# A change to a kernel

A Trainium2 kernel in Tile. Each change is traced through the code before it is run; then its result is given, and at the end why.

## The inputs

From the reference program:

~~~python
D_MODEL = 1024
BATCH = 1
SEQ = 512
DEPTH = 2
GRID_W = 64
CTX_LEN = 256
NORM_EPS = 1e-6
ROPE_BASE = 10000.0
Q_BLOCK = 128
MLA_HEADS = 6
MLA_Q_RANK = 256
MLA_KV_RANK = 128
MLA_NOPE = 64
MLA_ROPE = 32
MLA_V = 64
MLA_WIDTH = MLA_HEADS * MLA_V
MLA_SCALE = (MLA_NOPE + MLA_ROPE) ** -0.5
SWA_HEADS = 6
SWA_KV_HEADS = 2
SWA_REP = SWA_HEADS // SWA_KV_HEADS
SWA_HEAD_DIM = 64
SWA_WINDOW = 128
SWA_WIDTH = SWA_HEADS * SWA_HEAD_DIM
SWA_SCALE = SWA_HEAD_DIM ** -0.5
CONV_CH = 256
CONV_K = 3
MIX_WIDTH = MLA_WIDTH + SWA_WIDTH + CONV_CH
IN_SPLITS = (MLA_Q_RANK, MLA_KV_RANK, MLA_ROPE, SWA_WIDTH, SWA_KV_HEADS * SWA_HEAD_DIM, SWA_KV_HEADS * SWA_HEAD_DIM, CONV_CH, CONV_CH, CONV_CH)
IN_WIDTH = sum(IN_SPLITS)
N_EXPERTS = 16
EXPERT_FF = 512
EC_CAPACITY_FACTOR = 2
N_MOD = 6
kernel_name = 'hybrid_mla_swa_conv_ec_moe_dit'
_drawn_inputs = setup_inputs
def setup_inputs(seed: int = 0) -> dict:
    key = jax.random.key(seed)
    ks = jax.random.split(key, 21)
    f32 = jnp.float32
    D = D_MODEL
    def nrm(k, shape, scale):
        return jax.random.normal(k, shape, f32) * scale
    def gain(k, shape):
        return 1.0 + 0.02 * jax.random.normal(k, shape, f32)
    return {
        'x': nrm(ks[0], (BATCH, SEQ, D), 1.0),
        'c': nrm(ks[1], (BATCH, D), 1.0),
        'ctx': nrm(ks[2], (BATCH, CTX_LEN, D), 1.0),
        'c_ctx': nrm(ks[3], (D,), 1.0),
        'ada_w': nrm(ks[4], (DEPTH, D, N_MOD * D), 0.5 * D ** -0.5),
        'ada_b': nrm(ks[5], (DEPTH, N_MOD * D), 0.02),
        'norm1_g': gain(ks[6], (DEPTH, D)),
        'w_in': nrm(ks[7], (DEPTH, D, IN_WIDTH), D ** -0.5),
        'mla_q_norm_g': gain(ks[8], (DEPTH, MLA_Q_RANK)),
        'mla_w_uq': nrm(ks[9], (DEPTH, MLA_Q_RANK, MLA_HEADS * (MLA_NOPE + MLA_ROPE)), MLA_Q_RANK ** -0.5),
        'mla_kv_norm_g': gain(ks[10], (DEPTH, MLA_KV_RANK)),
        'mla_w_ukv': nrm(ks[11], (DEPTH, MLA_KV_RANK, MLA_HEADS * (MLA_NOPE + MLA_V)), MLA_KV_RANK ** -0.5),
        'swa_sink': nrm(ks[12], (DEPTH, SWA_HEADS), 0.5),
        'conv_w': nrm(ks[13], (DEPTH, CONV_K, CONV_CH), CONV_K ** -0.5),
        'w_o': nrm(ks[14], (DEPTH, MIX_WIDTH, D), MIX_WIDTH ** -0.5),
        'norm2_g': gain(ks[15], (DEPTH, D)),
        'router_w': nrm(ks[16], (DEPTH, D, N_EXPERTS), D ** -0.5),
        'exp_w_gate': nrm(ks[17], (DEPTH, N_EXPERTS, D, EXPERT_FF), D ** -0.5),
        'exp_w_up': nrm(ks[18], (DEPTH, N_EXPERTS, D, EXPERT_FF), D ** -0.5),
        'exp_w_down': nrm(ks[19], (DEPTH, N_EXPERTS, EXPERT_FF, D), EXPERT_FF ** -0.5),
        'final_norm_g': gain(ks[20], (D,)),
    }
def setup_inputs(seed=0):
    import zlib
    import numpy as np
    out = dict(_drawn_inputs(seed))
    spreads = {}
    factors = {'norm1_g': 5.315,
     'mla_q_norm_g': 26.76,
     'mla_kv_norm_g': 30.87,
     'swa_sink': 8.0,
     'norm2_g': 6.0,
     'final_norm_g': 8.874}
    for name, (base, spread) in spreads.items():
        noise = np.random.default_rng([zlib.crc32(name.encode()), seed]).standard_normal(out[name].shape)
        drawn = base * np.exp(spread * noise) if base else spread * noise
        out[name] = __import__('jax').numpy.asarray(drawn.astype(out[name].dtype))
    for name, factor in factors.items():
        out[name] = (out[name] * factor).astype(out[name].dtype)
    return out
~~~

## The kernel

This version passes the check below. Parts that the changes do not touch are left out, as marked.

~~~python
import math
from contextlib import ExitStack
import concourse.bass as bass
import concourse.tile as tile
from concourse import mybir
from concourse._compat import with_exitstack
from concourse.masks import make_identity
F32 = mybir.dt.float32
F32R = mybir.dt.float32r
I32 = mybir.dt.int32
U32 = mybir.dt.uint32
AF = mybir.ActivationFunctionType
OP = mybir.AluOpType
AX = mybir.AxisListType
PSUM = bass.MemoryType.PSUM
DRAM = bass.MemoryType.DRAM
D = 1024
KD = D // 128
NL, NCX = 512, 256
NT = NL + NCX
TB = NT // 128
CB = NCX // 128
DEPTH = 2
NE = 16
FF = 512
CAPL, CAPC = 64, 32
EPS = 1e-6
MLA_SCALE = 96 ** -0.5
SWA_SCALE = 64 ** -0.5
BIG = -1e30
NWIN = 15
RING_0 = 6
RING_A = 3
RING_B = (3, 9)
RING_D = (8, 7)
AHEAD = 2
PB = 5
PTB = 3
@with_exitstack
def hybrid_kernel(ctx: ExitStack, tc: tile.TileContext, a, out):
    nc = tc.nc
    V, S, G, PE, Q = nc.vector, nc.scalar, nc.gpsimd, nc.tensor, nc.sync
    def early(n):
        def wrap(f):
            def g(*args, **kw):
                with tc.high_priority(n):
                    return f(*args, **kw)
            return g
        return wrap
    def mm(o, l, r, start, stop):
        PE.matmul(o, l, r, start=start, stop=stop, skip_group_check=True)
    def pool(es, name, bufs=1, **kw):
        return es.enter_context(tc.tile_pool(name=name, bufs=bufs, reuse_waits="tile", **kw))
    const = pool(ctx, "const")
    ringa = pool(ctx, "ringa", RING_A)
    cycle = [ringa] * RING_A
    small = pool(ctx, "small", 4)
    mods = pool(ctx, "mods")
    PS = {}
    def psum(es, **kw):
        for tag, (n, bufs) in kw.items():
            PS[tag] = (pool(es, f"ps{tag}", bufs, space=PSUM), n, tag)
    dram = pool(ctx, "dram", space=DRAM)
    def slot(shape):
        cycle.append(cycle.pop(0))
        return cycle[-1].tile(shape, F32, name="slot", tag="slot")
    def more_slots(es, name, n, before, **kw):
        p = pool(es, name, n, **kw)
        at = len(cycle) - before
        cycle[at:at] = [p] * n
        return p
    def fewer_slots(p):
        cycle[:] = [c for c in cycle if c is not p]
    def psn(tag):
        p, n, tag = PS[tag]
        return p.tile([128, n], F32, name=tag, tag=tag)
    def ps_mm():
        return psn("mm")
    def ps_tp():
        return psn("tp")
    def ps_sc():
        return psn("sc")
    def bcast(src, off, parts, n):
        return bass.AP(tensor=src.tensor, offset=src.offset + off, ap=[[0, parts], [1, n]])
    ident = const.tile([128, 128], F32, name="ident")
    make_identity(nc, ident)
    ones = const.tile([128, 1], F32, name="ones")
    V.memset(ones, 1.0)
    mhalf = const.tile([128, 16], F32, name="mhalf")
    V.memset(mhalf, -0.5)
    cT = const.tile([128, KD, 2], F32, name="cT")
    Q.dma_start(cT, a["cc"])
    par = const.tile([128, DEPTH, 27], F32, name="par")
    sink = const.tile([128, DEPTH, 6], F32, name="sink")
    sT = const.tile([128, KD, 32], F32, name="sT")
    V.memset(sT, 0.0)
    S.activation(sT[:, :, 0:2], cT, AF.Silu)
    rw = const.tile([128, DEPTH, KD, NE], F32, name="rw")
    def late_consts():
        Q.dma_start(rw, a["router_w"].rearrange("l (k p) n -> p l k n", p=128))
        Q.dma_start(sink, bass.AP(tensor=a["swa_sink"].tensor, offset=a["swa_sink"].offset,
                                  ap=[[0, 128], [6, DEPTH], [1, 6]]))
        V.tensor_scalar(sink, sink, -1.0, None, op0=OP.mult)
    @early(-400)
    def parts(x, out, hi=None, sub=V):
        (hi or V.tensor_copy)(out[0], x)
        sub.tensor_tensor(out[1], x, out[0].bitcast(F32), op=OP.subtract)
    def rstd_of(ssq, n, inv):
        t = small.tile([128, 16], F32, name="rs_t")
        r = small.tile([128, 16], F32, name="rs_r")
        V.tensor_scalar(t[:, :n], ssq, inv, EPS, op0=OP.mult, op1=OP.add)
        G.tensor_tensor(r[:, :n], t[:, :n], mhalf[:, :n], op=OP.pow)
        return r
    modrow = [dram.tile([2, 6 * D], F32, name=f"modrow{li}") for li in range(DEPTH)]
    tabx = [dram.tile([NT if li == 0 else NL, D], F32, name=f"tabx{li}") for li in range(DEPTH)]
    acc = dram.tile([NT, D], F32, name="acc")
    class Ada:
        def __init__(self, li):
            self.li = li
            self.modT = mods.tile([128, 12, 4, 2], F32, name=f"modT{li}")
        def vec(self, v):
            return self.modT[:, 2 * v:2 * v + 2].rearrange("p n c r -> p (n c) r")
        def scale_of(self, name, v, g):
            t = mods.tile([128, KD, 2], F32, name=f"{name}_{self.li}")
            V.scalar_tensor_tensor(t, self.vec(v), 1.0, g[:, :, None].to_broadcast([128, KD, 2]),
                                   op0=OP.add, op1=OP.mult)
            return t
        def chunk(self, b, k):
            with tc.high_priority(-10 if self.li + b else 0):
                self.chunk_at(b, k)
        def chunk_at(self, b, k):
            if k == 0:
                self.ps = psn("ada")
            w = slot([128, 2048])
            Q.dma_start(w, a["ada_w"][self.li, k * 128:(k + 1) * 128, b * 2048:(b + 1) * 2048])
            if k == 4:
                self.mrow = PS["mrow"].tile([128, 512], F32, name="mrow", bufs=1)
                Q.dma_start(self.mrow, a["ada_b"][self.li, b])
            for q in range(4):
                mm(self.ps[32 * q:32 * q + 32, :512], sT[:, k, :], w[:, q * 512:(q + 1) * 512], k == 0, k == KD - 1)
# ... lines 141 to 156 left out
        def router(self):
            li = self.li
            self.rw, self.rb = [], []
            for r in range(2 if li == 0 else 1):
                wr = mods.tile([128, KD, NE], F32, name=f"wr{r}")
                V.tensor_tensor(wr, rw[:, li], self.a2[:, :, r:r + 1].to_broadcast([128, KD, NE]), op=OP.mult)
                self.rw.append(wr)
                ps = ps_tp()
                for k in range(KD):
                    mm(ps[:, :NE], self.b2[:, k, r:r + 1].to_broadcast([128, 128]), rw[:, li, k, :],
                       k == 0, k == KD - 1)
                rb = mods.tile([128, NE], F32, name=f"rb{r}")
                V.tensor_copy(rb, ps[:, :NE])
                self.rb.append(rb)
        def steps(self, banks):
            for b in banks:
                for k in range(0, KD, 2):
                    yield lambda k=k, b=b: (self.chunk(b, k), self.chunk(b, k + 1))
                yield lambda b=b: self.finish(b)
    def run(main, fill=(), start=0):
        main, fill = list(main), list(fill)
        done = 0
        for i, f in enumerate(main):
            f()
            want = len(fill) * max(0, i + 1 - start) // max(1, len(main) - start)
            while done < want:
                fill[done]()
                done += 1
    xres = ctx.enter_context(ExitStack())
    X = {}
    def layer(li, ada):
        upd = li == 0
        t0 = 0 if upd else NCX
        es = ExitStack()
# ... lines 191 to 196 left out
        def fill_a():
            if upd:
                ada.append(Ada(1))
                yield from m.steps([2])
                yield from ada[1].steps([0, 1, 2])
            for hf, i in ((0, 0), (0, 1), (1, 0)):
                yield lambda hf=hf, i=i: load_wo(hf, i)
        mixp = pool(es, f"mixa{li}")
        mixes = [None, [mixp.tile([128, 2, NT - t0], F32R, name=f"mixa{i}") for i in range(2)]]
        def M(blk, c0, c1):
            return [t[:, blk % 6, c0 - t0:c1 - t0] for t in mixes[blk // 6]]
        wraw, wo = {}, {}
        def load_wo(hf, i):
            wraw[hf, i] = slot([128, 4, 512])
            Q.dma_start(wraw[hf, i], a["wo"][li, hf, i])
        es_o = ExitStack()
        wq = {}
        def small_weights():
            wq["uq"] = outs.tile([128, 2, 6, 128], F32, name="wuq") if upd else slot([128, 2, 6, 128])
            wq["ukv"] = outs.tile([128, 768], F32, name="wukv") if upd else slot([128, 768])
            Q.dma_start(wq["uq"], a["wuq"][li])
            Q.dma_start(wq["ukv"], a["wukv"][li])
        with ExitStack() as es2:
            hin = pool(es2, f"hin{li}")
            PS["mrow"] = hin
            hT = [hin.tile([128, KD, NT], F32R, name=f"hT{i}") for i in range(2)]
            cosS = hin.tile([128, NL], F32, name="cosS")
            sinS = hin.tile([128, NL], F32, name="sinS")
            def tmp(n, name):
                return hin.tile([128, n], F32, name=name, tag="tmp", bufs=6 if upd else 5, padded_shape=[128, D])
# ... lines 227 to 241 left out
            def norm(tb, junk):
                src = xt[tb]
                if not upd:
                    src = X["xc"][tb] if tb < CB else X["xl"][tb - CB]
                sq = small.tile([128, 1], F32, name="ssq")
                S.activation(junk, src.rearrange("p (a b) -> p a b", a=2), AF.Square, accum_out=sq)
                r = rstd_of(sq, 1, 1.0 / D)
                V.tensor_scalar(xt[tb], src, r[:, 0:1], None, op0=OP.mult)
# ... lines 250 to 252 left out
            ropM = outs.tile([128, NL], F32, name="ropM")
            krl, krc = ropM[0:32, :], ropM[32:64, :NCX]
            cqg = outs.tile([128, 2, NT - t0], F32, name="cqg")
            ckvn = outs.tile([128, NT], F32, name="ckvn")
            mk = outs.tile([128, 640], F32, name="mk")
            qst = [outs.tile([128, NT - t0], F32R, name=f"qst{h}") for h in range(6)]
            kst = [[outs.tile([128, NT], F32R, name=f"kst{g}{i}") for i in range(2)] for g in range(2)]
            vs = outs.tile([128, TB, 128], F32, name="vs")
            with tc.high_priority(400):
                run(mod0[-1:])
            def hcols(r, c0, c1, k):
                ps = ps_tp()
                for c in range(c0, c1, 128):
                    PE.transpose(ps[:, c - c0:c - c0 + 128], xt[c // 128][:, k * 128:(k + 1) * 128], ident)
                t = hin.tile([128, NL], F32, name="ht", bufs=2)[:, :c1 - c0]
                S.activation(t, ps[:, :c1 - c0], AF.Identity, bias=m.b1[:, k, r:r + 1], scale=m.a1[:, k, r:r + 1])
                parts(t, [h[:, k, c0:c1] for h in hT], S.copy if r else None)
            W = {}
            def win(i, sub=V):
                if i // 2 not in W:
                    n = min(2, NWIN - i // 2 * 2)
                    W[i // 2] = slot([128, n, KD, 128])
                    Q.dma_start(W[i // 2], a["win"][li, :, i // 2 * 2:i // 2 * 2 + n])
                w = W[i // 2][:, i % 2]
                o = [hin.tile([128, KD, 128], F32R, name=f"w{j}", bufs=2) for j in range(2)]
                parts(w, o, S.copy, sub)
                return o
# ... lines 280 to 293 left out
            def proj_k(ps, w, k, c0, c1):
                for j, (p, q) in enumerate(((0, 0), (0, 1), (1, 0))):
                    mm(ps[:, :c1 - c0], w[p][:, k, :], hT[q][:, k, c0:c1], k + j == 0, k == KD - 1 and j == 2)
            first = {}
            def ctx_sums():
                def start():
                    S.copy(X["yc"][0][64:128], X["y"][64:128])
                    V.tensor_tensor(X["yc"][1][64:128], X["y"][64:128], X["yc"][0][64:128].bitcast(F32), op=OP.subtract)
                def piece(tb, hf):
                    ps, cs = psn("ada"), slice(hf * 512, hf * 512 + 512)
                    for i, y in enumerate(X["yc"]):
                        mm(ps, X["pl"][64:128, tb * 128:(tb + 1) * 128], y[64:128, cs], i == 0, i == 1)
                    x = X["xc"][tb][:, cs]
                    V.tensor_tensor(x, x, ps, op=OP.add)
                def end():
                    for tb in range(CB):
                        norm(tb, tmp(D, "junk").rearrange("p (a b) -> p a b", a=2))
# ... lines 311 to 347 left out
            def do_cq(i):
                pl, pc = proj(i, upd)
                S.activation(sqq[i][:, NCX:], pl, AF.Square)
                V.tensor_scalar(cqg[:, i, NCX - t0:], pl, par[:, li, 16 + i:17 + i], None, op0=OP.mult)
                if upd:
                    S.activation(sqq[i][:, :NCX], pc[:, :NCX], AF.Square)
                    V.tensor_scalar(cqg[:, i, :NCX], pc[:, :NCX], par[:, li, 16 + i:17 + i], None, op0=OP.mult)
            def do_ckv():
                pl, pc = proj(2, True)
                for p, c0, c1 in ((pl, NCX, NT), (pc, 0, NCX)):
                    S.activation(sqq[2][:, c0:c1], p[:, :c1 - c0], AF.Square)
                    V.tensor_scalar(ckvn[:, c0:c1], p[:, :c1 - c0], par[:, li, 18:19], None, op0=OP.mult)
            def do_kr():
                Q.dma_start(ropM[64:128], a["ropM"])
                pl, pc = proj(3, True)
                S.copy(krc, pc[64:96, :NCX])
                tr = tmp(NL, "tr")
                V.tensor_tensor(tr[0:32], pl[96:128, :], ropM[96:128], op=OP.mult)
                V.tensor_tensor(krl, pl[64:96, :], ropM[64:96], op=OP.mult)
                V.tensor_tensor(krl, krl, tr[0:32], op=OP.add)
            def do_stats():
# ... lines 369 to 379 left out
                m.rq = small.tile([128, 16], F32, name="rq")
                V.tensor_scalar(m.rq[:, tq:TB], rstd_of(ps[:, tq:TB], TB - tq, 1.0 / 256)[:, :TB - tq], MLA_SCALE, None,
                                op0=OP.mult)
            def do_norms():
                for c0, c1 in ((NCX, NT), (0, NCX)):
                    for rs, xs in ((m.rk, [ckvn]), (m.rq, [cqg[:, i] for i in range(2)] if upd or c0 else [])):
                        ps = ps_tp()
                        for tb in range(c0 // 128, c1 // 128) if xs else ():
                            PE.transpose(ps[:, tb * 128 - c0:tb * 128 - c0 + 128],
                                         rs[:, tb:tb + 1].to_broadcast([128, 128]), ident)
                        for x in xs:
                            o = 0 if rs is m.rk else t0
                            x = x[:, c0 - o:c1 - o]
                            V.tensor_tensor(x, x, ps[:, :c1 - c0], op=OP.mult)
            pend = []
            def roped(p, dst):
                x = tmp(NL, "rx")
                S.copy(x, p)
                t = tmp(NL, "rt")
                for i in range(4):
                    own, other = [slice(32 * j, 32 * j + 32) for j in (i, i ^ 1)]
                    V.tensor_tensor(t[own], p[other], sinS[other], op=OP.mult)
                G.tensor_tensor(x, x, cosS, op=OP.mult)
                V.tensor_tensor(x, x, t, op=OP.add)
                dst(x, NCX, NT)
            def flush():
                while pend:
                    pend.pop(0)()
            def put_q(j):
                def put(x, c0, c1):
                    for s in range(2):
                        q = qst[3 * s + j][:, c0 - t0:c1 - t0]
                        own, other = slice(64 * s, 64 * s + 64), slice(64 - 64 * s, 128 - 64 * s)
                        S.copy(q[own], x[own])
                        V.tensor_tensor(q[other], x[own], q[own].bitcast(F32), op=OP.subtract)
                return put
            def put_k(x, c0, c1):
                for g in range(2):
                    own, other = slice(64 * g, 64 * g + 64), slice(64 - 64 * g, 128 - 64 * g)
                    hi, lo = [k[:, c0:c1] for k in kst[g]]
                    S.copy(hi[own], x[own])
                    S.copy(hi[other], x[own])
                    V.tensor_tensor(lo[own], x[own], hi[own].bitcast(F32), op=OP.subtract)
                    V.tensor_copy(lo[other], lo[own].bitcast(F32))
            def do_k():
                Q.dma_start(mk, a["mask"])
                Q.dma_start(cosS, a["cosS"])
                Q.dma_start(sinS, a["sinS"])
                pl, pc = proj(4, True)
                put_k(pc[:, :NCX], 0, NCX)
                roped(pl, put_k)
            def do_q(j):
                pl, pc = proj(5 + j, upd)
                flush()
                if upd:
                    put_q(j)(pc[:, :NCX], 0, NCX)
                roped(pl, put_q(j))
# ... lines 437 to 442 left out
                def later():
                    for t0 in range(0, TB, 4):
                        n = min(4, TB - t0)
                        ps = ps_tp()
                        for i in range(n):
                            PE.transpose(ps[:, i * 128:(i + 1) * 128], t[:, (t0 + i) * 128:(t0 + i + 1) * 128], ident)
                        V.tensor_copy(vs[:, t0:t0 + n].rearrange("p a b -> p (a b)"), ps[:, :n * 128])
# ... lines 450 to 452 left out
            Z = {}
            def do_c(i):
                z = Z["z", i] = tmp(NT + 3, "z")
                for c in (0, NCX + 1, NT + 2):
                    G.memset(z[:, c:c + 1], 0.0)
                pl, pc = proj(9 + i, upd)
                flush()
                S.copy(z[:, lz], pl)
                if upd:
                    S.copy(z[:, cz], pc[:, :NCX])
            def do_u(i):
                z = Z["z", i]
                y = Z["y", i] = tmp(NT + 3, "y")
                pl, pc = proj(11 + i, upd)
                V.tensor_tensor(z[:, lz], z[:, lz], pl, op=OP.mult)
                if upd:
                    V.tensor_tensor(z[:, cz], z[:, cz], pc[:, :NCX], op=OP.mult)
                cw = [par[:, li, 19 + 2 * t + i:20 + 2 * t + i] for t in range(3)]
                V.tensor_scalar(y[:, s0:NT + 2], z[:, s0:NT + 2], cw[1], None, op0=OP.mult)
                for t in (0, 2):
                    V.scalar_tensor_tensor(y[:, s0:NT + 2], z[:, s0 - 1 + t:NT + 1 + t], cw[t], y[:, s0:NT + 2],
                                           op0=OP.mult, op1=OP.add)
            def do_b(i):
                y = Z["y", i]
                pl, pc = proj(13 + i, upd)
                V.tensor_tensor(y[:, lz], y[:, lz], pl, op=OP.mult)
                parts(y[:, lz], M(6 + i, NCX, NT), S.copy)
                if upd:
                    V.tensor_tensor(y[:, cz], y[:, cz], pc[:, :NCX], op=OP.mult)
                    parts(y[:, cz], M(6 + i, 0, NCX), S.copy)
# ... lines 483 to 493 left out
        mixes[0] = [mixbp.tile([128, 6, NT - t0], F32R, name=f"mixb{i}") for i in range(2)]
# ... lines 495 to 498 left out
        with ExitStack() as es2:
# ... lines 500 to 502 left out
            kt = [[at.tile([128, NT], F32R, name=f"kt{s}{i}") for i in range(2)] for s in range(2)]
            def keys_setup():
                for s in range(2):
                    for kr, c0, c1 in ((krl, NCX, NT), (krc, 0, NCX)):
                        hi, lo = [k[64:96, c0:c1] for k in kt[s]]
                        S.copy(hi, kr)
                        if s == 0:
                            tr = at.tile([128, NL], F32, name="tr", bufs=2)[64:96, :c1 - c0]
                            S.copy(tr, kr)
                            V.tensor_tensor(lo, tr, hi.bitcast(F32), op=OP.subtract)
                        else:
                            S.copy(lo, kt[0][1][64:96, c0:c1].bitcast(F32))
            va = at.tile([128, TB, 384], F32, name="va")
            def do_va():
                for tb in range(TB):
                    ps = ps_tp()
                    mm(ps[:, :384], ckvn[:, tb * 128:(tb + 1) * 128], wukv[:, 384:], True, True)
                    if tb % 2:
                        S.copy(va[:, tb, :], ps[:, :384])
                    else:
                        V.tensor_copy(va[:, tb, :], ps[:, :384])
            qh = [None, None]
            def prep(hp):
                def queries(s):
                    qh[s] = [at.tile([128, NT - t0], F32R, name=f"qh{s}{i}") for i in range(2)]
# ... lines 528 to 535 left out
                    t1, t2 = [at.tile([128, NL], F32, name="tr", bufs=2) for _ in range(2)]
# ... lines 537 to 543 left out
                def keys():
                    ps = ps_sc()
                    for c0, c1 in ((0, 512), (512, NT)):
                        mm(ps[:, c0:c1], wukv[:, hp * 128:(hp + 1) * 128], ckvn[:, c0:c1], True, True)
                    for s in range(2):
                        parts(ps[64 * s:64 * s + 64, :NT], [k[0:64] for k in kt[s]], S.copy)
                return [lambda: queries(0), keys, lambda: queries(1)]
            O = {}
            class Unit:
                def __init__(self, kind, n, tb):
                    self.kind, self.n, self.tb = kind, n, tb
                    self.lat = tb >= CB
                    if kind == "mla":
                        self.kbs = list(range(TB if self.lat else CB))
                    else:
                        self.kbs = [0, 1]
                        if self.lat:
                            self.kbs = list(range(max(CB, tb - 1), tb + 1)) + [0, 1] + list(range(tb + 1, min(TB, tb + 2)))
                    self.p, self.pt = [], []
                def scores(self):
# ... lines 564 to 572 left out
                    i = 0
                    while i < len(kbs):
                        j = i + 1
                        while j < len(kbs) and j % 4 and kbs[j] == kbs[j - 1] + 1:
                            j += 1
                        for b, (lq, key) in enumerate(pairs):
                            mm(sc[:, i * 128:j * 128], lq, key[:, kbs[i] * 128:(kbs[j - 1] + 1) * 128],
                               b == 0, b == len(pairs) - 1)
                        i = j
                    mx = small.tile([128, 1], F32, name="mx")
                    sm = small.tile([128, 1], F32, name="sm")
                    p = at.tile([128, NT], F32, name="p", tag="p", bufs=PB)
# ... lines 585 to 587 left out
                    else:
                        h = 3 * s + self.n
                        sk = sink[:, li, h:h + 1]
                        mask = mk[:, 128:128 + n] if tb == CB or not self.lat else mk[:, :n]
                        G.tensor_copy(p[:, n:n + 1], sk)
                        V.tensor_tensor_reduce(p[:, :n], sc[:, :n], mask, -SWA_SCALE, sk, OP.add, OP.min, mx)
                        S.activation(p[:, :n + 1], p[:, :n + 1], AF.Exp, bias=mx, scale=-1.0, accum_out=sm)
                    V.reciprocal(sm, sm)
                    (G if s and self.kind == "mla" else V).tensor_scalar(p[:, :n], p[:, :n], sm, None, op0=OP.mult)
                    self.p.append(p)
                def transpose(self):
                    p, nb = self.p[len(self.pt)], len(self.kbs)
                    pt = at.tile([128, TB, 128], F32, name="pt", bufs=PTB)
                    for b0 in range(0, nb, 4):
                        n = min(4, nb - b0)
                        ps = ps_tp()
                        for b in range(n):
                            PE.transpose(ps[:, b * 128:(b + 1) * 128], p[:, (b0 + b) * 128:(b0 + b + 1) * 128], ident)
                        o = pt[:, b0:b0 + n, :].rearrange("p a b -> p (a b)")
                        if b0 == 0:
                            S.copy(o, ps[:, :n * 128])
                        else:
                            V.tensor_copy(o, ps[:, :n * 128])
                    self.pt.append(pt)
                def values(self):
                    tb, kbs, pts = self.tb, self.kbs, self.pt
# ... lines 614 to 619 left out
                    for b, kb in enumerate(kbs):
                        for s in range(2):
                            if self.kind == "mla":
                                v = va[:, kb, (2 * self.n + s) * 64:(2 * self.n + s) * 64 + 64]
                            else:
                                v = vs[:, kb, 64 * s:64 * s + 64]
                            mm(o[64 * s:64 * s + 64, :], v, pts[s][:, b, :], b == 0, b == len(kbs) - 1)
                    if tb == last:
                        blk = self.n if self.kind == "mla" else 3 + self.n
                        parts(O[self.lat][:, :c0 + 128], M(blk, first * 128, (last + 1) * 128), S.copy)
            units, between = [], {}
            for n in range(3):
                for kind in ("swa", "mla"):
                    if kind == "swa":
                        at0 = len(units) + (2 if n else 1)
                        for i, f in enumerate(prep(n)):
                            between.setdefault(at0 + (i if upd else min(i, 1)), []).append(f)
                        if n == 0:
                            between.setdefault(2, []).append(keys_setup)
                            between.setdefault(at0 + 2, []).append(do_va)
                    units += [Unit(kind, n, tb) for tb in ([0, 2, 3, 1, 4, 5] if upd else [2, 3, 4, 5])]
            steps = []
            for i in range(len(units) + AHEAD):
                steps += between.get(i, [])
                new = units[i:i + 1]
# ... lines 645 to 650 left out
        esp.close()
        if not upd:
            X["xces"].close()
        psum(esp, mm=(512, 3), tp=(512, 3), lg=(512, 1))
        if upd:
            xp = pool(xres, "xl", side="right")
            X["xl"] = [xp.tile([128, D], F32, name=f"xl{i}") for i in range(4)]
            X["xces"] = ExitStack()
            xp = pool(X["xces"], "xc", side="right")
            X["xc"] = [xp.tile([128, D], F32, name=f"xc{i}") for i in range(2)]
            X["y"] = xp.tile([128, D], F32, name="y1")
            X["yc"] = [xp.tile([128, D], F32R, name=f"yc{i}") for i in range(2)]
            X["pl"] = xp.tile([128, NCX], F32R, name="pl1")
            for n, src in (("xl", "x"), ("xc", "ctx")):
                for i, t in enumerate(X[n]):
                    Q.dma_start(t, a[src][i * 128:(i + 1) * 128, :])
        es_b = ExitStack()
        ringb = more_slots(es_b, f"ringb{li}", RING_B[li], 3, side="right")
        load_wo(1, 1)
        wgus, wds = {}, {}
        @early(-30)
        def load_gu(e, q=Q):
            wgu = wgus[e] = []
            for w in ("exp_w_gate", "exp_w_up"):
                ws = []
                for k in range(0, KD, 4):
                    t = slot([128, 4, FF])
                    q.dma_start(t, a[w][li, e, k // 4])
                    ws += [t[:, i] for i in range(4)]
                wgu.append(ws)
        def load_d(e, q=Q):
            wd = wds[e] = []
            for k in range(0, 4, 2):
                t = slot([128, 2, D])
                q.dma_start(t, a["exp_w_down"][li, e, k // 2])
                wd += [t[:, 0], t[:, 1]]
        es_r = ExitStack()
        rt = pool(es_r, f"rt{li}", side="right")
        streams = ([2, 3, 4, 5], [0, 1]) if upd else ([2, 3, 4, 5],)
        g1 = []
        for r in range(len(streams)):
            t = rt.tile([128, D], F32, name=f"g1_{r}")
            Q.dma_start(t, bcast(modrow[li], r * 6 * D + 2 * D, 128, D))
            g1.append(t)
        es_w = ExitStack()
        wop = pool(es_w, f"wop{li}", 8, side="right")
        aff = []
        for r, grp in enumerate(streams):
            t = rt.tile([48, len(grp) * 64], F32, name=f"affT{r}")
            G.memset(t, 0.0)
            aff.append(t)
        sq2 = rt.tile([128, TB, 2], F32, name="sq2")
        lgp = rt.tile([128, TB, NE], F32, name="lgp")
        rss = {}
        def xrow(tb):
            return X["xc"][tb] if tb < CB else X["xl"][tb - CB]
        @early(200)
        def split_wo(hf, blk):
            o = [wop.tile([128, 512], F32R, name=f"wo{j}") for j in range(2)]
            parts(wraw[hf, blk // 4][:, blk % 4], o, S.copy)
            wo[blk] = o
        def wo_half(tb, hf, before=None, after=None, fill=()):
            r = 0 if tb >= CB else 1
            ps = ps_mm()
            for blk in range(8):
                if before:
                    before(blk)
                ma, mb = M(blk, tb * 128, (tb + 1) * 128)
                wa, wb = wo[blk]
# ... lines 720 to 723 left out
                if fill and blk in (2, 4, 7):
                    fill.pop(0)()
            t = rt.tile([128, 512], F32, name="t", bufs=2 if upd else 1)
            xh = xrow(tb)[:, hf * 512:(hf + 1) * 512]
# ... lines 728 to 730 left out
            if hf:
                sq = small.tile([128, 1], F32, name="ssq")
                V.tensor_tensor(sq, sq2[:, tb, 0:1], sq2[:, tb, 1:2], op=OP.add)
                rss[tb] = rstd_of(sq, 1, 1.0 / D)
        def route_half(tb, hf):
            r = 0 if tb >= CB else 1
            x = xrow(tb)
            xT = rt.tile([128, 4, 128], F32, name="xT", bufs=2)
            lg = small.tile([128, NE], F32, name="lg")
            def columns():
                ps = ps_tp()
                for k in range(4):
                    PE.transpose(ps[:, k * 128:(k + 1) * 128], x[:, (4 * hf + k) * 128:(4 * hf + k + 1) * 128], ident)
                S.copy(xT.rearrange("p a b -> p (a b)"), ps)
            def logits():
# ... lines 746 to 754 left out
                mx = small.tile([128, 1], F32, name="mx")
                V.tensor_reduce(mx, lg, axis=AX.X, op=OP.max, negate=True)
                sm = small.tile([128, 1], F32, name="sm")
                S.activation(lg, lg, AF.Exp, bias=mx, scale=1.0, accum_out=sm)
                V.reciprocal(sm, sm)
                V.tensor_scalar(lg, lg, sm, None, op0=OP.mult)
                xn = rt.tile([128, D], F32, name="xn", bufs=2)
                S.activation(xn, x, AF.Identity, scale=rs)
# ... lines 763 to 766 left out
            def place():
                if hf == 0:
                    return
                h, i = divmod(tb - CB, 2) if r == 0 else (tb, 0)
                ps = ps_tp()
                PE.transpose(ps[:NE, :128], lg, ident)
                V.tensor_copy(aff[r][32 * h:32 * h + NE, i * 128:(i + 1) * 128], ps[:NE, :128])
# ... lines 774 to 776 left out
        gidx = mods.tile([128, NE], I32, name="gidx")
        gw, slots = [], []
        class Choice:
            def __init__(self, r):
                self.r, self.c = r, 0
                self.val = rt.tile([48, caps[r]], F32, name=f"val{r}")
                self.idx = rt.tile([48, caps[r]], U32, name=f"idx{r}")
                self.a = [aff[r], rt.tile([48, 4 * caps[r]], F32, name=f"affb{r}")]
            def rounds(self, n):
                last = None
                for i in range(n):
                    c, (a0, a1) = self.c, self.a
# ... lines 789 to 797 left out
            def finish(self):
                r, cap, np_ = self.r, caps[self.r], nparts[self.r]
                rows = 128 // np_
                v0, v1 = self.val[0:NE], rt.tile([NE, cap], F32, name="mgv")
                V.tensor_copy(v1, self.val[32:48, ::-1])
                lt = rt.tile([NE, 2, 128], F32, name="lt")
                i0, i1, ge = [rt.tile([NE, cap], F32, name=f"mg{i}") for i in range(3)]
                def wide(x):
                    return x[:, None, :].to_broadcast([NE, np_, cap])
                V.tensor_scalar(i0, self.idx[0:NE], -4.0 * cap, None, op0=OP.add)
                V.tensor_copy(i1, self.idx[32:48, ::-1])
                V.tensor_tensor(ge, v0, v1, op=OP.is_ge)
                V.tensor_tensor(i0, i0, i1, op=OP.subtract)
                V.tensor_tensor(i0, i0, ge, op=OP.mult)
                lw = [lt[:, i].rearrange("p (q c) -> p q c", q=np_) for i in range(2)]
                V.scalar_tensor_tensor(lw[0], wide(i1), 4.0 * cap, wide(i0), op0=OP.add, op1=OP.add)
                V.tensor_tensor(lw[1], wide(v0), wide(v1), op=OP.max)
                ps = ps_tp()
                for i in range(2):
                    PE.transpose(ps[:, i * NE:(i + 1) * NE], lt[:, i, :], ident[:NE, :NE])
                if r == 1:
                    V.tensor_scalar(gidx[64:96], ps[64:96, :NE], float(NL), None, op0=OP.add)
                    st = mods.tile([128, NE // np_], F32, name=f"st{r}")
                    for q in range(np_):
                        V.tensor_copy(st[q * rows:(q + 1) * rows, :], ps[q * rows:(q + 1) * rows, q:NE:np_])
                else:
                    if upd:
# ... lines 825 to 828 left out
                    st = mods.tile([128, NE], F32, name=f"st{r}")
                    V.tensor_copy(st, ps[:, :NE])
                slots.append(st)
                w = mods.tile([128, NE], F32, name=f"gw{r}")
                V.tensor_copy(w, ps[:, NE:2 * NE])
                gw.append(w)
        m.router()
        ch = [Choice(r) for r in range(len(streams))]
        tbs = [tb for grp in streams for tb in grp]
        load_gu(0)
        load_d(0)
        if not upd:
            load_gu(1)
        steps = []
        for hf in range(2):
            for n, tb in enumerate(tbs):
                last = n == len(tbs) - 1
                wo_half(tb, hf, (lambda blk: split_wo(0, blk)) if hf + n == 0 else None,
                        (lambda blk: split_wo(1, blk)) if hf == 0 and last else None, steps)
                steps = route_half(tb, hf)
                if hf and tb < CB:
                    ch[0].rounds(4)
        es_w.close()
        es_m.close()
        es.close()
        es_d = ExitStack()
        ringd = more_slots(es_d, f"ringd{li}", RING_D[li], len(cycle))
        steps[0]()
        steps[1]()
        if upd:
            ch[0].finish()
            steps[2]()
            ch[1].rounds(4)
        else:
            steps[2]()
            ch[0].rounds(8)
# ... lines 865 to 868 left out
        psum(es_x, mm=(512, 2), tp=(512, 3), cb=(512, 3))
        ex = pool(es_x, f"ex{li}", 2, side="right")
        tok = ex.tile([128, NL], F32, name="tok", bufs=1)
        G.iota(tok, pattern=[[1, NL]], base=0, channel_multiplier=0, allow_small_or_imprecise_dtypes=True)
        g2 = [ex.tile([128, 512], F32, name="g2l", bufs=1)]
        for h in range(2):
            Q.dma_start(g2[0][64 * h:64 * h + 64, :], bcast(modrow[li], 5 * D + h * 512, 64, 512))
        if upd:
            g2.append(ex.tile([128, 256], F32, name="g2c", bufs=1))
# ... lines 878 to 880 left out
        def gather(e):
            if not upd and e % 2:
                return
            xg = xgs[e] = ex.tile([ng, D], F32, name="xg", bufs=1)
            c = e if upd else e // 2
            G.indirect_dma_start(out=xg, out_offset=None, in_=tabx[li],
                                 in_offset=bass.IndirectOffsetOnAxis(ap=gidx[:ng, c:c + 1], axis=0))
        def columns(e):
            if not upd and e % 2:
                xgTs[e] = xgTs[e - 1]
                return
            xg = xgs[e]
            xgT = xgTs[e] = ex.tile([128, KD, ng], F32, name="xgT", bufs=1)
# ... lines 894 to 904 left out
        def busy(n):
            ps = ps_tp()
            for i in range(n):
                PE.transpose(ps[:, i % 4 * 128:i % 4 * 128 + 128], ident, ident)
        hids, hTs = {}, {}
        def gate_up(e, r):
            xgT, wgu = xgTs[e], wgus[e]
            ps = ps_mm()
            if r == 0:
                n = FF
                c0 = 0 if upd else (e % 2) * CAPL
                for k in range(KD):
                    for s in range(2):
                        mm(ps[64 * s:64 * s + 64, :], xgT[:, k, c0:c0 + CAPL], wgu[s][k], k == 0, k == KD - 1)
            else:
                n = FF // 2
                for k in range(KD):
                    for q in range(4):
                        mm(ps[32 * q:32 * q + 32, :n], xgT[:, k, CAPL:],
                           wgu[q // 2][k][:, (q % 2) * n:(q % 2 + 1) * n], k == 0, k == KD - 1)
            gh = hids[e, r] = ex.tile([128, FF], F32, name="gh", bufs=2 if upd else 1)
            S.activation(gh[64:128, :n], ps[0:64, :n], AF.Silu)
            V.tensor_tensor(gh[0:64, :n], ps[64:128, :n], gh[64:128, :n], op=OP.mult)
        def hid_t(e, r):
            n = FF if r == 0 else FF // 2
            hid = hids[e, r]
            ps = ps_tp()
            for c in range(n // 128):
                PE.transpose(ps[:, c * 64:c * 64 + 64], hid[0:64, c * 128:(c + 1) * 128], ident[:64, :64])
            hT = hTs[e, r] = ex.tile([128, n // 2], F32, name=f"hTe{r}", bufs=2 if upd else 1)
            S.copy(hT, ps[:, :n // 2])
        Y = {}
        def down(e, r):
            wd, hT = wds[e], hTs[e, r]
            ps = ps_mm()
            np_ = nparts[r]
            n, rows = D // np_, 128 // np_
            for k in range(4):
                o = k * 64 if r == 0 else (k % 2) * 64 + (k // 2) * 32
                for q in range(np_):
                    mm(ps[rows * q:rows * (q + 1), :n], hT[:, o:o + rows], wd[k][:, q * n:(q + 1) * n], k == 0, k == 3)
            if e < in_dram:
                if r == 0:
                    Y["rows"] = ex.tile([ng, D], F32, name="ya")
                t = Y["rows"]
                for q in range(np_):
                    own = slice(rows * q, rows * (q + 1))
# ... lines 952 to 957 left out
            if r == 0:
                t = ex.tile([128, 512], F32, name="yt", bufs=1)
                V.scalar_tensor_tensor(t, ps, gw[0][:, e:e + 1], g2[0], op0=OP.mult, op1=OP.mult)
                y = ex.tile([128, 2, 512], F32R, name="yp", bufs=2 if upd else 3)
# ... lines 962 to 968 left out
            for q in range(np_):
                V.scalar_tensor_tensor(X["y"][i * rows:(i + 1) * rows, q * n:(q + 1) * n], ps[rows * q:rows * (q + 1), :n],
                                       gw[r][rows * q:rows * (q + 1), e:e + 1], g2[r][rows * q:rows * (q + 1), :],
                                       op0=OP.mult, op1=OP.mult)
        def places(r, g):
            nt = NL if r == 0 else NCX
            pl = X["pl"] if r else ex.tile([128, nt], F32R, name=f"pl{r}", bufs=2)
            G.tensor_scalar(pl, tok[:, :nt], slots[r][:, g:g + 1], None, op0=OP.is_equal)
            return pl
        def combine(terms):
            def piece(tb, hf):
                ps = psn("cb")
                for i, (pl, ys) in enumerate(terms):
                    mm(ps, pl[:, tb * 128:(tb + 1) * 128], ys[hf], i == 0, i == len(terms) - 1)
                x = X["xl"][tb][:, hf * 512:(hf + 1) * 512]
                V.tensor_tensor(x, x, ps, op=OP.add)
            for tb in range(len(streams[0])):
                for hf in range(2):
                    yield lambda tb=tb, hf=hf: piece(tb, hf)
        rs = range(len(streams))
        todo, pair = [], []
        in_dram = NE - 2 if upd else 0
        def finish(e, r):
            down(e, r)
            if e < in_dram:
                return
            if r == 0:
                pair.append((places(0, e), [Y[0][:, hf] for hf in range(2)]))
                if e % 2:
                    todo.extend(combine(pair[-2:]))
            elif e == NE - 1:
                places(1, e // 4)
        def final(steps, p):
            fg = p.tile([ng, D], F32, name="xg", bufs=1)
            Q.dma_start(fg, bcast(a["final_norm_g"], 0, 128, D))
            sq2 = p.tile([128, 4, 2], F32, name="sq2f", bufs=1)
            def block(tb):
                x = X["xl"][tb]
                for hf in range(2):
                    steps[2 * tb + hf]()
                    j = p.tile([128, 512], F32, name="gh", bufs=1)
                    S.activation(j, x[:, hf * 512:(hf + 1) * 512], AF.Square, accum_out=sq2[:, tb, hf:hf + 1])
                sq = small.tile([128, 1], F32, name="ssq")
                V.tensor_tensor(sq, sq2[:, tb, 0:1], sq2[:, tb, 1:2], op=OP.add)
                rs = rstd_of(sq, 1, 1.0 / D)
                V.scalar_tensor_tensor(x, x, rs[:, 0:1], fg, op0=OP.mult, op1=OP.mult)
                Q.dma_start(out[tb * 128:(tb + 1) * 128, :], x)
            for tb in range(4):
                block(tb)
        def fill(n):
            for f in todo[:n]:
                f()
            del todo[:n]
# ... lines 1022 to 1025 left out
        for e in range(NE + 1):
            ready = len(todo)
            if e + 1 < NE and e + 1 not in wgus:
                load_gu(e + 1, G if upd and e == 1 else Q)
            if e < NE:
                if e not in wds:
                    load_d(e, Q if upd or e > 1 else G)
                for r in reversed(rs):
# ... lines 1034 to 1052 left out
                    V.tensor_copy(t[:, 0:1], xgTs[NE - 1][:, 0, 0:1])
                    G.dma_start(t, acc[i * 128:(i + 1) * 128, :])
        if upd:
            fill(len(todo))
        else:
            final(todo, ex)
        es_x.close()
        es_b.close()
        es_d.close()
        fewer_slots(ringb)
        fewer_slots(ringd)
    ada = []
    with tc.manual_schedule(engines={mybir.EngineType.PE}):
        for li in range(DEPTH):
            layer(li, ada)
def rope_tables(n, rot):
    import numpy as np
    rows = n // 64
    row = np.repeat(np.arange(rows, dtype=np.float32), 64)
    col = np.tile(np.arange(64, dtype=np.float32), rows)
    nf = rot // 4
    inv = (np.float32(10000.0) ** (-np.arange(nf, dtype=np.float32) / np.float32(nf))).astype(np.float32)
    ang = np.concatenate([row[:, None] * inv, col[:, None] * inv], axis=-1)
    c, s = np.cos(ang).T, np.sin(ang).T
    return (np.concatenate([c, c]).astype(np.float32), np.concatenate([-s, s]).astype(np.float32))
def arrays_of(inputs):
    import numpy as np
    i = {k: np.asarray(v) for k, v in inputs.items()}
    a = {"x": i["x"][0], "ctx": i["ctx"][0], "ada_w": i["ada_w"], "swa_sink": i["swa_sink"],
         "router_w": i["router_w"], "final_norm_g": i["final_norm_g"]}
    for n, rows in (("exp_w_gate", 4), ("exp_w_up", 4), ("exp_w_down", 2)):
        w = i[n].reshape(DEPTH, NE, 2, rows, 128, -1)
        a[n] = w.transpose(0, 1, 2, 4, 3, 5)
    ab = np.zeros((DEPTH, 3, 4, 32, 512), np.float32)
    ab[:, :, :, 0:2] = i["ada_b"].reshape(DEPTH, 3, 4, 1, 512)
    a["ada_b"] = ab.reshape(DEPTH, 3, 128, 512)
    a["cc"] = np.stack([i["c"][0], i["c_ctx"]], -1).reshape(KD, 128, 2).transpose(1, 0, 2)
    def cols(v):
        return v.reshape(DEPTH, -1, 128).transpose(0, 2, 1)
    a["par"] = np.concatenate([cols(i["norm1_g"]), cols(i["norm2_g"]), cols(i["mla_q_norm_g"]),
                               cols(i["mla_kv_norm_g"]), cols(i["conv_w"]),
                               np.zeros((DEPTH, 128, 2), np.float32)], -1)
    wi = i["w_in"].reshape(DEPTH, KD, 128, -1).transpose(0, 2, 1, 3)
    o_kr, o_q, o_k, o_v, o_b, o_c, o_u = 384, 416, 800, 928, 1056, 1312, 1568
    def blk(o):
        return wi[..., o:o + 128]
    def qblk(j):
        return np.concatenate([wi[..., o_q + 64 * j:o_q + 64 * j + 64],
                               wi[..., o_q + 64 * (3 + j):o_q + 64 * (3 + j) + 64]], -1)
# ... lines 1102 to 1105 left out
    a["win"] = np.stack(blocks, 2)
    uq = i["mla_w_uq"].reshape(DEPTH, 2, 128, 6, 96).transpose(0, 2, 1, 3, 4)
    a["wuq"] = np.concatenate([uq, uq[..., 80:96], uq[..., 64:80]], -1)
    ukv = i["mla_w_ukv"].reshape(DEPTH, 128, 6, 2, 64).transpose(0, 1, 3, 2, 4)
    a["wukv"] = ukv.reshape(DEPTH, 128, 768)
    wo = i["w_o"]
    blks = [wo[:, 128 * b:128 * b + 128] for b in range(3)]
    blks += [np.concatenate([wo[:, 384 + 64 * j:448 + 64 * j], wo[:, 576 + 64 * j:640 + 64 * j]], 1) for j in range(3)]
    blks += [wo[:, 768:896], wo[:, 896:1024]]
    wo = np.stack(blks, 1).reshape(DEPTH, 2, 4, 128, 2, 512)
    a["wo"] = wo.transpose(0, 4, 1, 3, 2, 5)
    c, s = rope_tables(NL, 64)
# ... lines 1118 to 1120 left out
    z = np.zeros((128, 128), np.float32)
    q, k = np.arange(128)[:, None], np.arange(128)[None, :]
    before, after = np.where(k >= q, z, np.float32(BIG)), np.where(k <= q, z, np.float32(BIG))
    a["mask"] = np.concatenate([before, z, z, z, after], 1)
    return {k: np.ascontiguousarray(v) for k, v in a.items()}
def program(arrays):
    import concourse.bacc as bacc
    nc = bacc.Bacc("TRN2", target_bir_lowering=False, num_devices=1)
    aps = {n: nc.dram_tensor(f"in_{n}_dram", v.shape, mybir.dt.from_np(v.dtype), kind="ExternalInput").ap()
           for n, v in arrays.items()}
    out = nc.dram_tensor("out_0_dram", (NL, D), F32, kind="ExternalOutput").ap()
    with tile.TileContext(nc) as tc:
        hybrid_kernel(tc, aps, out)
    return nc
def kernel(**inputs):
    from concourse.bass_utils import run_bass_kernel_spmd as run
    arrays = arrays_of(inputs)
    nc = program(arrays)
    r = run(nc, [{f"in_{n}_dram": v for n, v in arrays.items()}], core_ids=[0])
    return r.results[0]["out_0_dram"].reshape(1, NL, D)
~~~

## The check

Each version is built for the chip and then run in the instruction-level simulator with its race detector on. The run must end, and the outputs must be finite and agree with the reference within bounds. A version can fail by a data race, a semaphore race, a deadlock, NaN or inf, wrong values, a read of memory that it has not written, or a refusal by the build. The simulator fills memory that was never written with NaN and refuses most reads of bytes that still belong to an earlier tile. Tile gives a tile its slot at its first write; tiles of one tag take their slots in the order in which the code first writes them, while other ready work may be reordered; a deadlock over slots is found when the kernel is built.

## Change 1, to the kernel above

~~~diff
--- before.py
+++ after.py
@@ -31,8 +31,8 @@
 NWIN = 15
 RING_0 = 6
 RING_A = 3
-RING_B = (3, 9)
-RING_D = (8, 7)
+RING_B = ((1, 1), (1, 4))
+RING_D = ((0, 4), (3, 2))
 AHEAD = 2
 PB = 5
 PTB = 3
@@ -64,13 +64,20 @@
     def slot(shape):
         cycle.append(cycle.pop(0))
         return cycle[-1].tile(shape, F32, name="slot", tag="slot")
-    def more_slots(es, name, n, before, **kw):
+    wide = []
+    def wide_slot(shape):
+        wide.append(wide.pop(0))
+        return wide[-1].tile(shape, F32, name="wslot", tag="wslot")
+    def more_slots(es, name, n, before, cyc=cycle, **kw):
+        if not n:
+            return None
         p = pool(es, name, n, **kw)
-        at = len(cycle) - before
-        cycle[at:at] = [p] * n
+        at = len(cyc) - before
+        cyc[at:at] = [p] * n
         return p
     def fewer_slots(p):
-        cycle[:] = [c for c in cycle if c is not p]
+        for cyc in cycle, wide:
+            cyc[:] = [c for c in cyc if c is not p]
     def psn(tag):
         p, n, tag = PS[tag]
         return p.tile([128, n], F32, name=tag, tag=tag)
@@ -665,19 +672,17 @@
                 for i, t in enumerate(X[n]):
                     Q.dma_start(t, a[src][i * 128:(i + 1) * 128, :])
         es_b = ExitStack()
-        ringb = more_slots(es_b, f"ringb{li}", RING_B[li], 3, side="right")
+        rings = [more_slots(es_b, f"ringb{li}", RING_B[li][0], 3, side="right"),
+                 more_slots(es_b, f"wideb{li}", RING_B[li][1], 0, wide, side="right")]
         load_wo(1, 1)
         wgus, wds = {}, {}
         @early(-30)
         def load_gu(e, q=Q):
             wgu = wgus[e] = []
             for w in ("exp_w_gate", "exp_w_up"):
-                ws = []
-                for k in range(0, KD, 4):
-                    t = slot([128, 4, FF])
-                    q.dma_start(t, a[w][li, e, k // 4])
-                    ws += [t[:, i] for i in range(4)]
-                wgu.append(ws)
+                t = wide_slot([128, KD, FF])
+                q.dma_start(t, a[w][li, e, 0])
+                wgu.append([t[:, i] for i in range(KD)])
         def load_d(e, q=Q):
             wd = wds[e] = []
             for k in range(0, 4, 2):
@@ -852,7 +857,8 @@
         es_m.close()
         es.close()
         es_d = ExitStack()
-        ringd = more_slots(es_d, f"ringd{li}", RING_D[li], len(cycle))
+        rings += [more_slots(es_d, f"ringd{li}", RING_D[li][0], len(cycle)),
+                  more_slots(es_d, f"wided{li}", RING_D[li][1], len(wide), wide)]
         steps[0]()
         steps[1]()
         if upd:
@@ -1059,8 +1065,8 @@
         es_x.close()
         es_b.close()
         es_d.close()
-        fewer_slots(ringb)
-        fewer_slots(ringd)
+        for p in rings:
+            fewer_slots(p)
     ada = []
     with tc.manual_schedule(engines={mybir.EngineType.PE}):
         for li in range(DEPTH):
@@ -1080,8 +1086,8 @@
     i = {k: np.asarray(v) for k, v in inputs.items()}
     a = {"x": i["x"][0], "ctx": i["ctx"][0], "ada_w": i["ada_w"], "swa_sink": i["swa_sink"],
          "router_w": i["router_w"], "final_norm_g": i["final_norm_g"]}
-    for n, rows in (("exp_w_gate", 4), ("exp_w_up", 4), ("exp_w_down", 2)):
-        w = i[n].reshape(DEPTH, NE, 2, rows, 128, -1)
+    for n, rows, cols in (("exp_w_gate", 8, 512), ("exp_w_up", 8, 512), ("exp_w_down", 2, 1024)):
+        w = i[n].reshape(DEPTH, NE, -1, rows, 128, cols)
         a[n] = w.transpose(0, 1, 2, 4, 3, 5)
     ab = np.zeros((DEPTH, 3, 4, 32, 512), np.float32)
     ab[:, :, :, 0:2] = i["ada_b"].reshape(DEPTH, 3, 4, 1, 512)
~~~

### Trace

1. The diff, hunk by hunk.
 - Constants: `RING_B` and `RING_D` become pairs (narrow count, wide count) per layer.
 - `wide`, `wide_slot`, `more_slots`, `fewer_slots`: a second rotation list, tag `wslot`, and a `cyc` argument. A count of 0 returns None.
 - Ring B: `ringb{li}` with `RING_B[li][0]` buffers, and a new right-side pool `wideb{li}` with `RING_B[li][1]` buffers.
 - `load_gu`: one [128, 8, 512] tile each for gate and up, instead of two [128, 4, 512] tiles each.
 - Ring D: `ringd{li}` and `wided{li}`, created after `es.close()`.
 - Layer end: every entry of `rings` goes through `fewer_slots`.
 - `arrays_of`: gate and up are reshaped to 8 row blocks of 512 columns; down keeps 2 row blocks of 1024.

2. Do the host array and the DMA agree? `exp_w_gate` is (2, 16, 1024, 512). `reshape(DEPTH, NE, -1, 8, 128, 512)` gives (2, 16, 1, 8, 128, 512), and the transpose gives (2, 16, 1, 128, 8, 512). `a[w][li, e, 0]` is [128, 8, 512], the shape of the tile. Element [p, k] is row 128k + p, which matches `xgT[:, k, ...]` against `wgu[s][k]`. For down, (2, 16, 512, 1024) becomes (2, 16, 2, 2, 128, 1024), then (2, 16, 2, 128, 2, 1024), and `k // 2` is still 0 or 1. The values are placed correctly.

3. Does the loop name `cols` break the helper `cols`? `def cols(v)` is executed after the loop and rebinds the name before `cols(i["norm1_g"])`. In `Choice.finish`, `def wide(x)` is local to that method and does not touch the outer list. Both names hold.

4. Do the list helpers keep identity? The default `cyc=cycle` is the list object, and both `cyc[at:at] = ...` and `cyc[:] = ...` change it in place. `fewer_slots(None)` removes nothing, because no entry is None. After layer 0, `wideb0` and `wided0` leave `wide`, so layer 1 starts with an empty list. This closes.

5. Space per partition. A narrow slot is 2048 × 4 = 8192 bytes and a wide slot is 4096 × 4 = 16384 bytes.
 - Ring B, layer 0: before 3 × 8192 = 24576; after 8192 + 16384 = 24576.
 - Ring B, layer 1: before 9 × 8192 = 73728; after 8192 + 4 × 16384 = 73728.
 - Ring D, layer 0: before 8 × 8192 = 65536; after 4 × 16384 = 65536.
 - Ring D, layer 1: before 7 × 8192 = 57344; after 3 × 8192 + 2 × 16384 = 57344.
 The sums are equal at each point, so there is no growth to refuse.

6. Narrow rotation in layer 0. If the list holds only the three `ringa` entries, as the argument 3 suggests, `ringb0` is inserted at index 0. `load_wo(1, 1)` takes it, and the two tiles of `load_d(0)` take `ringa` entries. Their earlier holders are `wraw` tiles, which `split_wo` reads during the first `wo_half` calls, before any expert. Those releases do not depend on expert weights. This part advances.

7. Wide rotation in layer 1. `wideb1` has four entries. `load_gu(0)` and `load_gu(1)`, both called before ring D exists, take four tiles. Each has its own buffer, so expert 0 can have gate and up resident together. With `wided1` added at index 0 there are six buffers. Does layer 0 have the same margin? It has not: `RING_B[0][1]` is 1.

8. Wide rotation in layer 0, by hand. After `wideb0` is created, `wide = [wideb0]`, with one buffer of tag `wslot`. The code then reaches `m.router()`, `ch = ...` and `load_gu(0)`, all before `es.close()` and before `wided0` is made.
 - Gate: `wide.append(wide.pop(0))` leaves [wideb0], and `wide[-1].tile(...)` is tile G0 from `wideb0`.
 - Up: the same rotation leaves [wideb0], giving tile U0, also from `wideb0`.
 The four buffers of `wided0` are added later and serve only tiles requested later. U0 is already bound to pool `wideb0`.

9. Who frees the buffer for U0? G0 is first written by its DMA and takes the only buffer. The DMA that first writes U0 needs that buffer, hence the release of G0, which depends on all accessors of G0. These are the matmuls of expert 0 in `gate_up`.

10. Can those matmuls finish without U0? In the r = 0 branch the order is `for k in range(KD)`, `for s in range(2)`, operand `wgu[s][k]`. At k = 0, s = 0 reads G0[0]; at k = 0, s = 1 reads U0[0]; at k = 1, s = 0 reads G0[1]; and so on to k = 7, where G0[7] is read. G0[1] to G0[7] are therefore read after a matmul on U0[0]. The r = 1 branch has the same shape: q = 0 and 1 read `wgu[0][k]`, q = 2 and 3 read `wgu[1][k]`, inside one k. `for r in reversed(rs)` indicates context first, then latents, so G0 also has readers in two groups.

11. Could reordering free G0? The kernel runs under `tc.manual_schedule(engines={mybir.EngineType.PE})`, so the PE follows code order. The Trainium skill, on TensorE, states that MATMULs start and complete in program order; only LDWEIGHTS may be pulled ahead. The matmul on G0[1] stays behind the matmul on U0[0]. Even with free order, r = 0 needs `hids` made from both halves in one PSUM tile, but the fixed order already suffices for the cycle.

12. Could the priority of `load_gu` help? `@early(-30)` changes only the rank of the DMA; it adds no buffer. Could U0 be written first? Tiles of one tag take slots in code order, and that reversal would merely leave G0 waiting for a release of U0. The split into two half tiles per weight, which formerly drew from a mixed ring of `ringa` and `ringb`, no longer gives another source.

13. The cycle is therefore: U0's DMA waits for the release of G0; that release waits for the matmuls on G0[1..7]; those wait behind the matmul on U0[0]; and that waits for U0's DMA. Lines left out around the expert loop cannot change it, since `load_gu(0)`, the pool count and `gate_up` are all printed.

14. Weighing. The host layout, names, shapes and byte totals close without fault, and layer 1 has enough wide buffers. The single fault is in layer 0: one `wslot` buffer for two tiles that are needed together. It is certain on every schedule and does not depend on data. Slot allocation happens while the kernel is built, so the forecast is a deadlock over slots found at the build, before any value is computed.

Verdict before the run: it deadlocks (chance of passing: 3 in 100).

### Result

The version deadlocked.

~~~text
DeadlockException: Deadlock detected!
Tile wslot_3916 (needed by I-3917, InstDMACopy from kernel.py::684) is waiting for a slot of tag 'wslot' (without tag= or offset=, a tile's tag is its name) of pool 'wideb0' (bufs=1); all of that tag's slots are held by wslot_3914.
Tile slot_5047 (needed by I-5048, InstDMACopy from kernel.py::690) is waiting for a slot of tag 'slot' (without tag= or offset=, a tile's tag is its name) of pool 'ringa' (bufs=3); all of that tag's slots are held by slot_3918, slot_3920, slot_4904.
Tile slot_5192 (needed by I-5193, InstDMACopy from kernel.py::690) is waiting for a slot of tag 'slot' (without tag= or offset=, a tile's tag is its name) of pool 'ringb0' (bufs=1); all of that tag's slots are held by slot_4906.
Tile wslot_5045 (needed by I-5046, InstDMACopy from kernel.py::684) is waiting for a slot of tag 'wslot' (without tag= or offset=, a tile's tag is its name) of pool 'wided0' (bufs=4); all of that tag's slots are held by wslot_4797, wslot_4799, wslot_4900, wslot_4902.
Tile xg_4884 (needed by I-4887, InstDMACopy from kernel.py::892) is waiting for a slot of tag 'xg' (without tag= or offset=, a tile's tag is its name) of pool 'ex0' (bufs=1); all of that tag's slots are held by xg_4793.
If the tiles on a line above must be live at the same time, raise bufs= for their tag or give some of them another tag.
  line 1144, in kernel: nc = program(arrays)
  line 1138, in program: with tile.TileContext(nc) as tc:
~~~

## Trying a fix

Steps 8 to 13 already found this fault. `wslot_3916`, needed by `I-3917` at line 684, is U0; `wslot_3914`, holding `wideb0` (bufs=1), is G0. The repair requests both once `wided0` exists, because a second wide buffer in ring B would cost 16384 bytes.

~~~diff
--- before.py
+++ after.py
@@ -841,5 +841,6 @@
         ch = [Choice(r) for r in range(len(streams))]
         tbs = [tb for grp in streams for tb in grp]
-        load_gu(0)
+        if not upd:
+            load_gu(0)
         load_d(0)
         if not upd:
@@ -860,4 +861,6 @@
         rings += [more_slots(es_d, f"ringd{li}", RING_D[li][0], len(cycle)),
                   more_slots(es_d, f"wided{li}", RING_D[li][1], len(wide), wide)]
+        if upd:
+            load_gu(0)
         steps[0]()
         steps[1]()
~~~

With `wide` holding four `wided0` entries before `wideb0`, experts 0 and 1 take the four and G2 takes `wideb0`. U2 then waits only for expert 0's matmuls, which come earlier in PE order. Layer 1 keeps its order, and no pool grows. The narrow ring of four still covers two down tiles per expert. The remaining risk is a left-out line around the expert loop, or a later fault that the deadlock hid. Chance of passing: 87 in 100.

The patched version passed the check.

The run confirms that both hunks together cure the slot deadlock and hide no second fault from the check; neither was tested alone, and the patched version was not run on a chip. All the merged tiles stay. Layer 0 gives up requesting expert 0's gate and up before the output projection, and `wideb0` stays unused until expert 2. Another place to mend is `RING_B[0] = (0, 2)`, at 8192 bytes more, untested.

## Why change 1 failed

The deciding rule is Tile's, shown by the message and the code: a tile needs a free slot of its own pool and tag at its first write, and buffers of a pool created later do not help a tile already bound. Before the change, three `ringa` and three `ringb0` buffers served the narrow rotation. Once the `wraw` tiles were released, those six could hold expert 0's four half tiles and two down tiles together.

On a chip. The build stops while the instructions are being ordered, so no program exists and nothing reaches a chip.

The trace in hindsight. Steps 8 to 10 decided it: one `wideb0` buffer, two tiles bound to it before `wided0` exists, and matmuls that alternate between them. The byte recount of step 5 holds, as do the four plus two wide buffers of step 7.

Step 6 rested on a guess that the narrow list held only three `ringa` entries. `RING_A = 3` and the holders in the message fit a list of those three and one `ringb0` entry. Step 10's "indicates context first" leans on left-out lines, though either order of r closes the cycle. Step 11's remark that `hids` needs both halves is not what closes the cycle: G0's release needs the matmuls that read G0, and G0[1] to G0[7] are read behind the matmul on U0[0]. So "certain on every schedule" in step 14 holds because the PE keeps the interleaved code order. Layer 1's wide rotation, cleared in step 7, keeps its counts and its order of requests in the patched version, which passed.

To carry over. When small tiles are merged into larger ones at equal bytes, count, for each layer and at the moment of each request, the buffers in the pool that the rotation picks against the tiles bound to that pool that one interleaved matmul loop needs live together. A pool added later does not help a tile already bound to an earlier one.
